# A change to a kernel

A Trainium2 kernel in Tile. Each change is traced through the code before it is run; then its result is given, and at the end why.

## The inputs

From the reference program:

~~~python
D_MODEL = 1024
BATCH = 1
SEQ = 512
DEPTH = 4
N_MIXERS = 4
N_CONV_LAYERS = (DEPTH + 3) // 4
N_HGRN_LAYERS = (DEPTH + 2) // 4
N_MLSTM_LAYERS = (DEPTH + 1) // 4
N_SB_LAYERS = DEPTH // 4
D_FF = 2816
FFN_CONV = 3
CONV_WIDTH = 31
HGRN_EXPAND = 128
HGRN_HEADS = D_MODEL // HGRN_EXPAND
HGRN_FDIM = HGRN_HEADS * HGRN_EXPAND
HGRN_VDIM = D_MODEL // HGRN_HEADS
HGRN_CHUNK = 32
MLSTM_INNER = 2 * D_MODEL
MLSTM_HEADS = 4
MLSTM_HDIM = MLSTM_INNER // MLSTM_HEADS
MLSTM_CONV = 4
MLSTM_QKV_BLOCK = 4
MLSTM_CHUNK = 64
SB_HEADS = 16
SB_HDIM = D_MODEL // SB_HEADS
SB_BLOCK = 128
DN_ALPHA = (2.0 * DEPTH) ** 0.25
DN_BETA = (8.0 * DEPTH) ** -0.25
LN_EPS = 1e-5
RMS_EPS = 1e-6
kernel_name = 'hybrid_interleaved_conditioned_trunk'
~~~

The reference program's inputs, by name, type and shape:

~~~text
x: float32 [1, 512, 1024]
c: float32 [1, 1024]
ada_w: float32 [4, 1024, 6144]
ada_b: float32 [4, 6144]
post_ln_g: float32 [4, 2, 1024]
post_ln_b: float32 [4, 2, 1024]
ffn_w_up: float32 [4, 1024, 5632]
ffn_conv_w: float32 [4, 3, 5632]
ffn_conv_b: float32 [4, 5632]
ffn_w_down: float32 [4, 2816, 1024]
cc_w_pw1: float32 [1, 1024, 2048]
cc_b_pw1: float32 [1, 2048]
cc_dw_w: float32 [1, 31, 1024]
cc_dw_b: float32 [1, 1024]
cc_ln_g: float32 [1, 1024]
cc_ln_b: float32 [1, 1024]
cc_w_pw2: float32 [1, 1024, 1024]
cc_b_pw2: float32 [1, 1024]
hg_lb_logits: float32 [4, 1024]
hg_w_in: float32 [1, 1024, 4096]
hg_norm_g: float32 [1, 128]
hg_w_out: float32 [1, 1024, 1024]
ml_w_up: float32 [1, 1024, 4096]
ml_conv_w: float32 [1, 4, 2048]
ml_conv_b: float32 [1, 2048]
ml_w_q: float32 [1, 512, 4, 4]
ml_w_k: float32 [1, 512, 4, 4]
ml_w_v: float32 [1, 512, 4, 4]
ml_w_gates: float32 [1, 6144, 8]
ml_b_gates: float32 [1, 8]
ml_norm_g: float32 [1, 2048]
ml_skip: float32 [1, 2048]
ml_w_down: float32 [1, 2048, 1024]
sb_w_qkv: float32 [1, 1024, 3072]
sb_w_out: float32 [1, 1024, 1024]
~~~

## The kernel

This version passes the check below. Parts that the changes do not touch are left out, as marked.

~~~python
import math
from contextlib import ExitStack, contextmanager
import numpy as np
import concourse.bass as bass
import concourse.tile as tile
from concourse import mybir
from concourse._compat import with_exitstack
F32 = mybir.dt.float32
F32R = mybir.dt.float32r
AF = mybir.ActivationFunctionType
ALU = mybir.AluOpType
PSUM = bass.MemoryType.PSUM
P = 128
D = 1024
T = 512
KD = D // P
NT = T // P
DEPTH = 4
D_FF = 2816
NF = D_FF // P
ALPHA = (2.0 * DEPTH) ** 0.25
LN_EPS = 1e-5
RMS_EPS = 1e-6
I32 = mybir.dt.int32
CONV_W = 31
CONV_G = 7
CONV_PE = 4 * CONV_G
HC = 32
QKS = 6
STEPS = dict(q0=-1.69, k0=-0.87, z0=-0.6, z1=-0.39, s0=-0.19, w0=0.2, s1=0.3, w1=0.5, m0=1.13)
# ... lines 31 to 36 stand in the diff
FB = 4
WBUFS = 3
TAIL = 3
HEAD = 3
C_CONVW, C_CONVB, C_ADAB, C_PG, C_PB, C_MIX = 0, 132, 176, 224, 240, 256
def pack_up(w):
    k, n = w.shape
    return w.reshape(k // P, P, n // P, P).transpose(2, 1, 0, 3).reshape(n // P, P, (k // P) * P)
def pack_down(w):
    k, n = w.shape
    a = w.reshape(k // (2 * P), 2, P, n // T, T)
    return a.transpose(3, 0, 2, 1, 4).reshape((n // T) * (k // (2 * P)), P, 2 * T)
def cols(v):
    return v.reshape(-1, P).T
def pack(inp):
    a = {k: np.asarray(v) for k, v in inp.items()}
# ... lines 53 to 55 left out
    o["ident"] = np.eye(P, dtype=np.float32)
    for i in range(DEPTH):
        o[f"ada{i}"] = a["ada_w"][i].T.reshape(48, P, D)
        mix = []
# ... lines 60 to 62 left out
        elif i == 1:
            mix = [cols(a["hg_lb_logits"].reshape(-1))]
        elif i == 2:
            mix = [cols(a["ml_conv_w"][0].reshape(-1)), cols(a["ml_conv_b"][0]), cols(a["ml_norm_g"][0]),
                   cols(a["ml_skip"][0])]
        par = np.concatenate(
            [cols(a["ffn_conv_w"][i].reshape(-1)), cols(a["ffn_conv_b"][i]), cols(a["ada_b"][i]),
             cols(a["post_ln_g"][i].reshape(-1)), cols(a["post_ln_b"][i].reshape(-1))] + mix, axis=1)
# ... lines 71 to 90 left out
    p_, f_ = np.arange(P)[:, None], np.arange(P)[None, :]
# ... lines 92 to 115 left out
class Trunk:
    def __init__(self, ctx, tc, ins, out):
        self.ctx, self.tc, self.nc, self.ins, self.out = ctx, tc, tc.nc, ins, out
        nc = self.nc
        E = ctx.enter_context
        self.const = E(tc.tile_pool(name="const", bufs=1))
        self.wp = E(tc.tile_pool(name="wp", bufs=2))
        self.xp = E(tc.tile_pool(name="xp", bufs=1))
        self.sp = E(tc.tile_pool(name="sp", bufs=2))
        self.ps = E(tc.tile_pool(name="ps", bufs=1, space=PSUM))
        self.psum(mm="012345", tr="67")
        self.ident = self.const.tile([P, P], F32, name="ident")
# ... lines 128 to 145 left out
        self.due = None
# ... lines 147 to 149 left out
    def psum(self, **tags):
        self.turn = {tag: [int(b) for b in banks] for tag, banks in tags.items()}
# ... lines 152 to 177 left out
        for _ in range(n):
# ... lines 179 to 184 left out
    def unit(self, w, u, name, gate=None, rowc=None, pool=None, bufs=WBUFS, prio=WPRIO):
        nc = self.nc
        pool = pool or self.wp
        with self.tc.high_priority(offset=prio):
            raw = self.wp.tile([P, D], F32, tag="raw", bufs=3, name=f"r_{name}_{u}")
            nc.sync.dma_start(out=raw, in_=w[u])
            if gate is not None:
                r = raw.rearrange("p (a c) -> p a c", a=2)
                gr = gate.rearrange("p (a c) -> p a c", a=1).broadcast_to([P, 2, T])
                if rowc is None:
                    nc.vector.tensor_tensor(out=r, in0=r, in1=gr, op=ALU.mult)
                else:
                    nc.vector.scalar_tensor_tensor(out=r, in0=r, scalar=rowc, in1=gr, op0=ALU.mult, op1=ALU.mult)
            return self.parts(raw, f"{name}_{u}", pool, bufs)
# ... lines 199 to 206 left out
    def bank(self, name, tag="mm"):
        b = self.turn[tag].pop(0)
        self.turn[tag].append(b)
        return self.ps.tile([P, T], F32, tag=f"bank{b}", name=name)
    @contextmanager
    def together(self, *ready):
        traced = self.nc.cur_bb.bb.instructions
        n = len(traced)
        with self.tc.manual_schedule(engines={mybir.EngineType.PE}), self.tc.high_priority(offset=GPRIO):
            yield
        first = next(z for z in self.nc.cur_bb.bb.instructions[n:] if type(z).__name__ == "InstMatmult")
        for r in ready:
            self.tc.add_manual_dep(first, r.ins.name, mybir.DependencyInfo(mybir.DependencyClass.Sync, mybir.DependencyReason.DATA),
                                   reason="together")
    def trbank(self, name):
        return self.bank(name, "tr")
    def up_mm(self, ps, hl, c0, c1, ks=range(KD)):
        n = 3 * ks[0]
        for k in ks:
            wh, wl = (z[:, k * P:(k + 1) * P] for z in hl)
            for a, b in ((wh, self.hh), (wh, self.hl), (wl, self.hh)):
                self.nc.tensor.matmul(ps[:, c0:c1], a, b[:, k, c0:c1], start=(n == 0), stop=(n == 3 * KD - 1))
                n += 1
    def up_head(self, w, us, name):
        hl = {}
        for u in us:
            hl[u] = self.unit(w, u, name)
            self.pre[u] = self.bank(f"p_{name}_{u}")
            self.up_mm(self.pre[u], hl[u], 0, T // 2)
        for u in us:
            self.up_mm(self.pre[u], hl[u], T // 2, T)
    def up(self, w, u, name, fills=1):
        if u in self.pre:
            ps = self.pre.pop(u)
        else:
            hl = self.unit(w, u, name)
            ps = self.bank(f"p_{name}_{u}")
            self.up_mm(ps, hl, 0, T)
        self.fill(fills)
        return ps
    def ring(self, pool, src, name, keep=False, slots=None):
        nc = self.nc
        memo = {}
        def act(k, h):
            key = k if keep else (k, h)
# ... lines 252 to 258 stand in the diff
                    nc.scalar.copy(ah, src[k])
                    nc.vector.tensor_tensor(out=al, in0=src[k], in1=ah.bitcast(F32), op=ALU.subtract)
                memo[key] = ah, al
            return memo[key]
        return act
    def down(self, w, nk, act, name, halves, evict, head=0, tail=0, gate=None, rowc=None, early=0, turn=None):
        npair = nk // 2
        def load(h, kp):
            return self.unit(w, h * npair + kp, name, None if gate is None else gate[:, h * T:(h + 1) * T], rowc)
        def mm(bank, h, t, kp, hl, first, last):
            for a in range(2):
                ah, al = act(2 * kp + a, h)
                ts_ = slice(t * P, (t + 1) * P)
                wh, wl = (z[:, a * T:(a + 1) * T] for z in hl)
                for n, (l, r) in enumerate(((ah, wh), (al, wh), (ah, wl))):
                    self.nc.tensor.matmul(bank, l[:, ts_], r, start=(kp == first and a == n == 0),
                                          stop=(kp == last and a == 1 and n == 2))
        if early:
            hls = [load(0, kp) for kp in range(early)]
            for t0 in (0, 2):
                banks = [self.bank(f"pe_{name}_{t0 + t}") for t in range(2)]
                for kp in range(early):
                    for t in range(2):
                        mm(banks[t], 0, t0 + t, kp, hls[kp], 0, early - 1)
                for t in range(2):
                    evict(0, t0 + t, banks[t], True)
            self.psum(**turn)
        for h in range(halves):
            banks = [self.bank(f"p_{name}_{h}_{t}") for t in range(NT)]
            k0 = early if h == 0 else 0
            nh = head if h == 0 else 0
            nt = tail if h == halves - 1 else 0
            end = npair - 1
            hls = [load(h, kp) for kp in range(k0, nh)]
            for t0 in (0, 2):
                for kp in range(k0, nh):
                    for t in (t0, t0 + 1):
                        mm(banks[t], h, t, kp, hls[kp], k0, end)
            for kp in range(max(nh, k0), npair - nt):
                hl = load(h, kp)
                for t in range(NT):
                    mm(banks[t], h, t, kp, hl, k0, end)
            hls = [load(h, kp) for kp in range(npair - nt, npair)]
            for t in range(NT):
# ... lines 303 to 308 stand in the diff
        gb = ep.tile([P, D], F32, name=f"gate{i}_{which}")
        if not (which == 1 and i):
            for q in range(2):
                dg = self.sp.tile([P, T], F32, tag="u", bufs=4, name=f"dg{i}_{which}_{q}")
                for j in range(4):
                    nc.vector.tensor_scalar(out=dg[:, j * P:(j + 1) * P], in0=self.ident,
                                            scalar1=gc[:, 4 * q + j:4 * q + j + 1], scalar2=None, op0=ALU.mult)
                ps = self.bank(f"gb{i}_{which}_{q}", tag)
                nc.tensor.matmul(ps, self.onesr.bitcast(F32), dg, start=True, stop=True)
                nc.scalar.copy(gb[:, q * T:(q + 1) * T], ps)
            return gb
        name = f"dg{i}_{which}"
        raw = self.wp.tile([P, D], F32, tag="raw", bufs=3, name=f"r_{name}")
        nc.vector.tensor_tensor(out=raw.rearrange("p (a c) -> p a c", a=KD),
                                in0=self.ident.rearrange("p (a c) -> p a c", a=1).broadcast_to([P, KD, P]),
                                in1=gc[:, 0:KD].rearrange("p (a c) -> p a c", c=1).broadcast_to([P, KD, P]), op=ALU.mult)
        hl = self.parts(raw, name)
        for q in range(2):
            ps = self.bank(f"gb{i}_{which}_{q}", tag)
            for z in range(2):
                nc.tensor.matmul(ps, self.onesr, hl[z][:, q * T:(q + 1) * T], start=(z == 0), stop=(z == 1))
            nc.scalar.copy(gb[:, q * T:(q + 1) * T], ps)
        return gb
    def post_rows(self, i, which, tile):
        nc = self.nc
        rows = []
        for n in ("png", "pnb"):
            r = tile(f"{n}{i}_{which}")
            nc.sync.dma_start(out=r, in_=self.ins[f"{n}{i}"][which:which + 1, :].broadcast_to([P, D]))
            rows.append(r)
        return rows
    def settle(self):
        nc = self.nc
        if self.due is None:
            return
        g, b = self.post_rows(*self.due, lambda n: self.wp.tile([P, D], F32, tag="raw", bufs=3, name=n))
        self.due = None
        for t in range(NT):
            nc.vector.tensor_tensor(out=self.X[t], in0=self.X[t], in1=g, op=ALU.mult)
            nc.vector.tensor_tensor(out=self.X[t], in0=self.X[t], in1=b, op=ALU.add)
    def mod_cols(self, i, which, prev):
        nc = self.nc
        ac = self.adac[i]
        sh = ac[:, (0 if which == 0 else 24):][:, :KD]
        sc = ac[:, (8 if which == 0 else 32):][:, :KD]
# ... lines 354 to 363 left out
    def new_h(self, name):
        self.hh = self.xp.tile([P, KD, T], F32R, tag="hh", name=f"hh_{name}")
        self.hl = self.xp.tile([P, KD, T], F32R, tag="hl", name=f"hl_{name}")
    def make_h(self, n, t, G, B, name):
        nc = self.nc
        ts_ = slice(t * P, (t + 1) * P)
        for q in range(2):
            ps = self.trbank(f"tr_{name}_{t}_{q}")
            for j in range(4):
                k = 4 * q + j
                nc.tensor.transpose(ps[:, j * P:(j + 1) * P], n[:, k * P:(k + 1) * P], self.ident)
            hf = self.sp.tile([P, 4, P], F32, tag="u", bufs=4, name=f"hf_{name}_{t}_{q}")
            for j in range(4):
                k = 4 * q + j
                if q == 0:
                    nc.scalar.activation(out=hf[:, j, :], in_=ps[:, j * P:(j + 1) * P], func=AF.Identity,
                                         scale=G[:, k:k + 1], bias=B[:, k:k + 1])
                else:
                    nc.vector.tensor_scalar(out=hf[:, j, :], in0=ps[:, j * P:(j + 1) * P], scalar1=G[:, k:k + 1],
                                            scalar2=B[:, k:k + 1], op0=ALU.mult, op1=ALU.add)
            hh = self.hh[:, 4 * q:4 * q + 4, ts_]
            nc.scalar.copy(hh, hf)
            (nc.gpsimd if q == 0 else nc.vector).tensor_tensor(out=self.hl[:, 4 * q:4 * q + 4, ts_], in0=hf,
                                                               in1=hh.bitcast(F32), op=ALU.subtract)
    def first_h(self, i, w=None, us=(), name=None):
        nc, tc = self.nc, self.tc
        G, B = self.mod_cols(i, 0, None)
        self.new_h("first")
        with tc.tile_pool(name="start", bufs=1, side="right", reuse_waits="tile") as st:
            hl = []
            for u in us:
                self.pre[u] = self.bank(f"p_{name}_{u}")
            for k in range(KD):
                self.ada_unit(st, 8)
                self.ada_unit(st, 8)
                ps = self.trbank(f"tr_first_{k}")
                for t in range(NT):
                    nc.tensor.transpose(ps[:, t * P:(t + 1) * P], self.X[t][:, k * P:(k + 1) * P], self.ident)
                hf = self.sp.tile([P, T], F32, tag="u", bufs=4, name=f"hf_first_{k}")
                nc.scalar.activation(out=hf, in_=ps, func=AF.Identity, scale=G[:, k:k + 1], bias=B[:, k:k + 1])
                nc.scalar.copy(self.hh[:, k, :], hf)
                nc.vector.tensor_tensor(out=self.hl[:, k, :], in0=hf, in1=self.hh[:, k, :].bitcast(F32), op=ALU.subtract)
                for n in range(min(k, len(us))):
                    self.up_mm(self.pre[us[n]], hl[n], 0, T, [k])
# ... lines 408 to 422 stand in the diff
            nc.vector.tensor_tensor(out=bias, in0=bias, in1=gate, op=ALU.mult)
            for t in range(NT):
                nc.vector.scalar_tensor_tensor(out=self.X[t], in0=self.X[t], scalar=ALPHA, in1=bias, op0=ALU.mult, op1=ALU.add)
            alpha = 1.0
        if nxt is not None:
            G, B = self.mod_cols(nxt[0], nxt[1], (i, which))
        st = {}
        begun = set()
        def evict(h, t, ps, partial=False):
            hs = slice(h * T, (h + 1) * T)
            a = 1.0 if (h, t) in begun else alpha
            if partial:
                begun.add((h, t))
                nc.vector.scalar_tensor_tensor(out=self.X[t][:, hs], in0=self.X[t][:, hs], scalar=a, in1=ps,
                                               op0=ALU.mult, op1=ALU.add)
                return
            if h == 0:
                st[t] = self.sp.tile([P, 2, 6], F32, tag="st", bufs=4, name=f"st_{name}_{t}")
            X = self.X[t]
            nc.vector.scalar_tensor_tensor(out=X[:, hs], in0=X[:, hs], scalar=a, in1=ps, op0=ALU.mult, op1=ALU.add)
            nc.vector.bn_stats(out=st[t][:, h, :], in_=X[:, hs])
            if h == 0:
                return
            mv = self.rstd(st[t], name + str(t))
            if nxt is None:
                for q in range(2):
                    hs = slice(q * T, (q + 1) * T)
                    nc.vector.scalar_tensor_tensor(out=X[:, hs], in0=X[:, hs], scalar=mv[:, 0:1], in1=pg[:, hs],
                                                   op0=ALU.subtract, op1=ALU.mult)
                    nc.vector.scalar_tensor_tensor(out=X[:, hs], in0=X[:, hs], scalar=mv[:, 2:3], in1=pb[:, hs],
                                                   op0=ALU.mult, op1=ALU.add)
                    nc.sync.dma_start(out=self.out[t * P:(t + 1) * P, hs], in_=X[:, hs])
                return
            self.normalise(X, X, mv, split=False)
            if t == 0:
                self.new_h(name)
            self.make_h(X, t, G, B, name)
        return gate, evict
    def rstd(self, st, name):
# ... lines 462 to 464 left out
        nc.vector.tensor_scalar(out=mv[:, 1:2], in0=mv[:, 1:2], scalar1=LN_EPS, scalar2=None, op0=ALU.add)
# ... lines 466 to 478 left out
    def conformer(self, nxt):
        nc, tc, ins = self.nc, self.tc, self.ins
# ... lines 481 to 488 left out
        with tc.tile_pool(name="cf", bufs=1, reuse_waits="tile") as op, ExitStack() as es, \
                tc.tile_pool(name="cd", bufs=1, space=bass.MemoryType.DRAM) as dr:
# ... lines 491 to 494 left out
            cf = es.enter_context(tc.tile_pool(name="cg", bufs=1, reuse_waits="tile"))
# ... lines 496 to 509 left out
            for j in range(KD):
                pa = self.up(ins["pw1"], j, "pw1", fills=1)
                pg = self.up(ins["pw1"], KD + j, "pw1", fills=2)
                sg = self.sp.tile([P, T], F32, tag="u", bufs=4, name=f"sg{j}")
# ... lines 514 to 528 left out
                for g in range(CONV_G):
                    for cb in range(4):
                        nc.tensor.matmul(pc[32 * cb:32 * cb + 32, :], lw[:, g * 4 + cb, :],
                                         R[:, cb, nd + 4 * g:nd + 4 * g + T], start=(g == 0), stop=(g == CONV_G - 1),
                                         tile_position=(0, 32 * cb))
# ... lines 534 to 543 left out
            cf = es.enter_context(tc.tile_pool(name="ch", bufs=1, reuse_waits="tile"))
# ... lines 545 to 548 left out
            us = []
# ... lines 550 to 553 left out
                v = cf.tile([P, T], F32, tag="us", bufs=3, name=f"cs{j}")
                nc.scalar.activation(out=v, in_=ps, func=AF.Silu, scale=lng(j), bias=lnb(j))
                us.append(v)
            bias = cf.tile([P, D], F32, name="bpw2")
            nc.sync.dma_start(out=bias, in_=ins["bpw2"].broadcast_to([P, D]))
            gate, evict = self.sub_end(cf, i, 0, nxt, bias)
            act = self.ring(cf, us, "cu", keep=True)
            self.down(ins["pw2"], KD, act, "pw2", 2, evict, tail=TAIL, gate=gate)
    def hgrn(self, nxt):
        nc, tc, ins = self.nc, self.tc, self.ins
        i = 1
        H = KD
        par = self.par[i]
        with tc.tile_pool(name="hg", bufs=1, reuse_waits="tile") as op, ExitStack() as es:
            og = [op.tile([P, T], F32, name=f"og{k}") for k in range(H)]
            ng = op.tile([P, 1], F32, name="hng")
            nc.sync.dma_start(out=ng, in_=ins["hng"])
            vs = es.enter_context(ExitStack())
            vp = vs.enter_context(tc.tile_pool(name="hv", bufs=1, side="right", reuse_waits="tile"))
            hp = es.enter_context(tc.tile_pool(name="hh", bufs=1, reuse_waits="tile"))
            rst = hp.tile([P, T], F32, name="rst")
            nc.sync.dma_start(out=rst, in_=ins["rst"])
            msk = vp.tile([P, P], I32, name="hmask")
            nc.sync.dma_start(out=msk, in_=ins["hmask"])
            S0 = vp.tile([P, P], F32, name="S0")
            nc.vector.memset(S0, 0.0)
            lg = [par[:, C_MIX + l * H:C_MIX + (l + 1) * H] for l in range(DEPTH)]
            lb = hp.tile([P, 8, H], F32, name="lb")
            mx, sm = lb[:, 4, :], lb[:, 5, :]
# ... lines 583 to 587 left out
            nc.scalar.activation(out=lb[:, 0:DEPTH, :], in_=lb[:, 0:DEPTH, :], func=AF.Exp)
            nc.vector.tensor_tensor(out=sm, in0=lb[:, 0, :], in1=lb[:, 1, :], op=ALU.add)
            for l in range(2, DEPTH):
                nc.vector.tensor_tensor(out=sm, in0=sm, in1=lb[:, l, :], op=ALU.add)
            nc.vector.reciprocal(out=sm, in_=sm)
            for l in range(i + 1):
                nc.vector.tensor_tensor(out=lb[:, l, :], in0=lb[:, l, :], in1=sm, op=ALU.mult)
            cum = lb[:, 6, :]
            nc.vector.tensor_copy(cum, lb[:, 0, :])
            for l in range(1, i + 1):
                nc.vector.tensor_tensor(out=cum, in0=cum, in1=lb[:, l, :], op=ALU.add)
            nc.vector.tensor_tensor(out=cum, in0=cum, in1=lb[:, 0, :], op=ALU.subtract)
            oml = lb[:, 7, :]
            nc.vector.tensor_scalar(out=oml, in0=cum, scalar1=-1.0, scalar2=1.0, op0=ALU.mult, op1=ALU.add)
            v = [[vp.tile([P, T], F32, tag="va", bufs=8, name=f"hv{t}_{h}") for h in range(2)] for t in range(NT)]
            def put_v(h, t, ps):
# ... lines 604 to 623 stand in the diff
                nc.scalar.activation(out=F, in_=F, func=AF.Identity, scale=oml[:, hd:hd + 1], bias=cum[:, hd:hd + 1])
# ... lines 625 to 642 stand in the diff
                bl, br = at(B, HC - 1), at(B, HC // 2 - 1)
                nc.vector.tensor_tensor(out=fl(2), in0=bl, in1=br, op=ALU.subtract)
                nc.vector.tensor_copy(fl(0), br)
                nc.vector.tensor_copy(fl(1), bl)
                nc.scalar.activation(out=ex, in_=ex, func=AF.Exp)
                QP, KP, QD, KD_ = wt("QP", hd), wt("KP", hd), wt("QD", hd), wt("KD", hd)
                nc.vector.tensor_tensor(out=c3(G), in0=c3(B), in1=bc(br), op=ALU.subtract)
                nc.scalar.activation(out=B, in_=G, func=AF.Exp)
                nc.vector.tensor_tensor(out=QP, in0=Q, in1=B, op=ALU.mult)
                nc.scalar.activation(out=F, in_=G, func=AF.Exp, scale=-1.0)
                nc.vector.tensor_tensor(out=KP, in0=K, in1=F, op=ALU.mult)
# ... lines 654 to 661 stand in the diff
                sT = wt("sT", hd)
                nc.vector.tensor_tensor(
                    out=sT.bitcast(I32).rearrange("p (b t) -> p b t", b=NT),
# ... lines 665 to 698 stand in the diff
                nc.vector.tensor_reduce(out=ms[:, 0:4], in_=sq.rearrange("p (b d) -> p b d", b=NT),
                                        axis=mybir.AxisListType.X, op=ALU.add)
# ... lines 701 to 745 stand in the diff
        H, DH, NM = 4, 512, 16
        par = self.par[i]
        cw = lambda tap, m: par[:, C_MIX + tap * NM + m:C_MIX + tap * NM + m + 1]
        cb, ngc, skc = ((lambda m, o=o: par[:, C_MIX + o + m:C_MIX + o + m + 1]) for o in (64, 80, 96))
        offs = [0, 512, 896, 1152]
        with tc.tile_pool(name="mx", bufs=1, reuse_waits="tile") as mp, \
                tc.tile_pool(name="md", bufs=1, space=bass.MemoryType.DRAM) as dr:
            xc = [mp.tile([P, T], F32, name=f"xc{m}") for m in range(NM)]
            with tc.tile_pool(name="ma", bufs=1, reuse_waits="tile") as ap:
                vd = [dr.tile([2, P, D], F32, name=f"mvd{h}") for h in range(H)]
                Sr = [ap.tile([P, 1280], F32, name=f"Sr{h}") for h in range(H)]
                self.psum(mm="012", at="34", sm="5", tr="67")
                self.up_head(ins["mup"], [0, 1, 2], "mup")
                self.turn["mm"] = [0, 1]
                tri = ap.tile([P, P], F32, name="tri")
# ... lines 761 to 770 left out
                pG = self.bank("mgates", "sm")
                cnt = [0] * 4
                def gate_mm(q, w, x):
                    nc.tensor.matmul(pG[32 * q:32 * q + 32, :], w, x, start=(cnt[q] == 0), stop=(cnt[q] == 7),
                                     tile_position=(0, 32 * q))
                    cnt[q] += 1
                def scores(hd, ys):
                    for sb in range(NT):
                        n = T - sb * P
                        ps = self.bank(f"ms{hd}_{sb}", "at")
                        for q in range(4):
                            c = q % 2 * T
                            xh, xl, yh, yl = ys[q // 2]
                            for k, (a, b) in enumerate(((yh, xh), (yh, xl), (yl, xh))):
# ... lines 785 to 790 left out
                gate = self.gate_rows(mp, i, 0)
                for hd in range(H):
# ... lines 793 to 796 left out
                    for q in range(4):
# ... lines 798 to 816 left out
                        qT, kT, B, vT = (bd[:, 32 + z * P:32 + (z + 1) * P] for z in range(4))
# ... lines 818 to 825 left out
                        if q % 2 == 0:
                            ys.append([ap.tile([P, w], F32R, tag=n, bufs=2, name=f"{n}{m}")
                                       for n, w in (("whi", D), ("wlo", D), ("ph", 1280), ("pl", 1280))])
                        xh, xl, yh, yl = (z[:, q % 2 * T:(q % 2 + 1) * T] for z in ys[-1])
                        wh, wl = (z[:, D + q % 2 * P:D + (q % 2 + 1) * P] for z in ys[-1][2:])
# ... lines 831 to 842 left out
                        vs = ap.tile([P, T], F32, tag="y", bufs=4, name=f"mvs{m}")
# ... lines 844 to 886 left out
                for hd in range(H):
# ... lines 888 to 916 left out
                    for t in range(NT):
                        pn = self.bank(f"mn{hd}_{t}", "at")
                        for sb in range(t + 1):
                            o = offs[sb] + (t - sb) * P
                            vh, vl = (z[:, sb % 2 * T:(sb % 2 + 1) * T] for z in vu[sb // 2])
# ... lines 922 to 935 left out
                    for q in range(4):
                        m = 4 * hd + q
                        nc.vector.tensor_scalar(out=xc[m], in0=xc[m], scalar1=skc(m), scalar2=None, op0=ALU.mult)
                        pt = self.trbank(f"mt{m}")
# ... lines 940 to 947 left out
            with tc.tile_pool(name="mb", bufs=1, reuse_waits="tile") as bp:
                self.psum(mm="012345", tr="67")
                gate, evict = self.sub_end(bp, i, 0, nxt, gate=gate)
                self.down(ins["mdn"], NM, self.ring(bp, xc, "mu"), "mdn", 2, evict, tail=TAIL, gate=gate)
    def stick(self, nxt):
        nc, tc, ins = self.nc, self.tc, self.ins
# ... lines 954 to 956 left out
        with tc.tile_pool(name="so", bufs=1, reuse_waits="tile") as op, ExitStack() as es:
            so = []
            kp = es.enter_context(tc.tile_pool(name="sk", bufs=1, reuse_waits="tile"))
            v = [kp.tile([P, D], F32, name=f"sv{t}") for t in range(NT)]
            last = []
# ... lines 962 to 979 left out
            gate = self.gate_rows(op, i, 0, "mm")
            free = [(kp, f"n{j}") for j in range(QKS)] + [(op, f"o{j}") for j in range(2 * KD)]
            def slot(name, keep=False):
                s = next(f for f in free if not keep or f[0] is op)
                free.remove(s)
                z = s[0].tile([P, T], F32R, tag=s[1], name=name)
                z_slot[name] = s
                return z
# ... lines 988 to 1007 left out
            def keys(p):
                ks, kx = ([slot(f"{n}{p}{hh}") for hh in range(2)] for n in ("sk", "sx"))
                pk = self.up(ins["sqk"], KD + p, "sqk")
# ... lines 1011 to 1065 left out
            def mix(p, av):
                po = self.bank(f"so{p}", "z")
                for sb in range(NT):
                    n = T - sb * P
                    for hh in range(2):
                        c = (2 * p + hh) * HD
                        nc.tensor.matmul(po[HD * hh:HD * hh + HD, sb * P:], v[sb][:, c:c + HD], av[hh][:, offs[sb]:offs[sb] + n],
                                         start=(sb == 0), stop=(sb == NT - 1), tile_position=(0, HD * hh))
                so.append([slot(f"so{z}{p}", True) for z in "hl"])
                nc.scalar.copy(so[p][0], po)
                nc.vector.tensor_tensor(out=so[p][1], in0=po, in1=so[p][0].bitcast(F32), op=ALU.subtract)
# ... lines 1077 to 1094 left out
            op = es.enter_context(tc.tile_pool(name="sf", bufs=1, reuse_waits="tile"))
            gate, evict = self.sub_end(op, i, 0, nxt, gate=gate)
            self.down(ins["swo"], KD, lambda k, h: so[k], "swo", 2, evict, tail=TAIL, gate=gate,
                      early=3, turn=dict(mm="012345", tr="67"))
    def ffn(self, i, nxt):
# ... lines 1100 to 1102 left out
        with tc.tile_pool(name=f"g{i}", bufs=1, reuse_waits="tile") as gp:
# ... lines 1104 to 1115 left out
            for j in range(NF):
                pg = self.up(up_w, j, f"f{i}")
                cg = conv(pg, j, "cg")
                pv = self.up(up_w, NF + j, f"f{i}", fills=2 if j < 4 else 1)
# ... lines 1120 to 1124 left out
                if j == NF - 4:
                    gate = self.gate_rows(gp, i, 1)
            self.flush(99, 0)
            self.apool = None
            gate, evict = self.sub_end(gp, i, 1, nxt, gate=gate)
            self.down(dn_w, NF, self.ring(gp, gs, f"gr{i}"), f"d{i}", 2, evict, tail=TAIL, gate=gate)
@with_exitstack
def trunk_kernel(ctx, tc, ins, out, layers=range(DEPTH), parts=("mix", "ffn")):
    k = Trunk(ctx, tc, ins, out)
    todo = [(i, w) for i in layers for w in (0, 1) if ("mix", "ffn")[w] in parts]
    started = set()
    for n, (i, w) in enumerate(todo):
        nxt = todo[n + 1] if n + 1 < len(todo) else None
# ... lines 1138 to 1141 left out
        if n == 0:
# ... lines 1143 to 1146 left out
            else:
                with tc.tile_pool(name="start", bufs=1, reuse_waits="tile") as st:
# ... lines 1149 to 1157 left out
def launch(inputs, **kw):
# ... lines 1159 to 1162 left out
    ins = {k: nc.dram_tensor(f"in_{k}_dram", v.shape, mybir.dt.from_np(v.dtype), kind="ExternalInput").ap()
# ... lines 1164 to 1171 left out
~~~

## The check

Each version is built for the chip and then run in the instruction-level simulator with its race detector on. The run must end, and the outputs must be finite and agree with the reference within bounds. A version can fail by a data race, a semaphore race, a deadlock, NaN or inf, wrong values, a read of memory that it has not written, or a refusal by the build. The simulator fills memory that was never written with NaN and refuses most reads of bytes that still belong to an earlier tile. Tile gives a tile its slot at its first write; tiles of one tag take their slots in the order in which the code first writes them, while other ready work may be reordered; a deadlock over slots is found when the kernel is built. The race detector takes semaphore waits and drains, with what follows from them, as order. Queue order serves between TensorE's matmuls and transposes, except in the row-tile case below; on another engine it does not order a compute instruction's write after an earlier compute instruction's read, whatever the distance. It also counts as data races, when nothing orders them, two engines on one PSUM bank and 32-partition quadrant, reads included; two matmuls from different row tiles of one tiling mode into one bank and quadrant; and two Pool instructions in which different Q7 cores both read or both write the same 16 partitions, the cores being counted from each operand's start partition. A wait on an engine's compute instruction covers its earlier compute instructions. Most reads of SBUF or PSUM bytes last written under another tensor's name are refused, padding included.

## Change 1, to the kernel above

~~~diff
--- before.py
+++ after.py
@@ -31,6 +31,11 @@
 ORD = (0, 1, 3, 2)
 WPRIO = 150
 GPRIO = 40
+HA = (1.5, 1.5, 2.5, 2.5, 3.5, 4.5)
+HB = (2.52, 3.52, 3.53, 4.9, 4.9, 5.9)
+HA_END = (1.5, 1.5, 2.5, 2.5, 3.5, 4.5)
+HB_END = (2.52, 3.52, 3.53, 4.9, 4.9)
+SB = 15
 QB = 3
 ZTB, SPB, SHB, SLB = 4, 2, 1, 1
 CB = 4
@@ -252,7 +257,7 @@
             if key not in memo:
                 with self.tc.high_priority(offset=WPRIO):
                     if slots:
-                        ah, al = slots[2 * k:2 * k + 2]
+                        ah, al = slots(k)
                     else:
                         ah = pool.tile([P, T], F32R, tag="ah", bufs=8, name=f"{name}h{k}_{h}")
                         al = pool.tile([P, T], F32R, tag="al", bufs=8, name=f"{name}l{k}_{h}")
@@ -303,6 +308,37 @@
                 for q, kp in enumerate(range(npair - nt, npair)):
                     mm(banks[t], h, t, kp, hls[q], k0, end)
                 evict(h, t, banks[t])
+    def down_early(self, w, nk, act, name, evict, gate=None, rowc=None, early=3):
+        npair = nk // 2
+        def load(h, kp):
+            return self.unit(w, h * npair + kp, name, None if gate is None else gate[:, h * T:(h + 1) * T], rowc)
+        def mm(bank, h, t, kp, hl, first, last):
+            for a in range(2):
+                ah, al = act(2 * kp + a, h)
+                ts_ = slice(t * P, (t + 1) * P)
+                wh, wl = (z[:, a * T:(a + 1) * T] for z in hl)
+                for n, (l, r) in enumerate(((ah, wh), (al, wh), (ah, wl))):
+                    self.nc.tensor.matmul(bank, l[:, ts_], r, start=(kp == first and a == n == 0),
+                                          stop=(kp == last and a == 1 and n == 2))
+        hls = [load(1, kp) for kp in range(early)]
+        for t in range(NT):
+            bank = self.bank(f"pe_{name}_{t}")
+            for kp in range(early):
+                mm(bank, 1, t, kp, hls[kp], 0, early - 1)
+            evict(1, t, bank, True)
+            yield
+        banks = [self.bank(f"p_{name}_0_{t}") for t in range(NT)]
+        for kp in range(early):
+            hl = load(0, kp)
+            for t in range(NT):
+                mm(banks[t], 0, t, kp, hl, 0, npair - 1)
+        hls = {(h, kp): load(h, kp) for kp in range(early, npair) for h in range(2)}
+        for t in range(NT):
+            for h in range(2):
+                bank = self.bank(f"p_{name}_1_{t}") if h else banks[t]
+                for kp in range(early, npair):
+                    mm(bank, h, t, kp, hls[h, kp], early if h else 0, npair - 1)
+                evict(h, t, bank)
     def gate_rows(self, ep, i, which, tag="tr"):
         nc = self.nc
         gc = self.adac[i][:, (16 if which == 0 else 40):]
@@ -408,15 +444,15 @@
                 if k < len(us):
                     hl.append(self.unit(w, us[k], name, pool=st, bufs=len(us), prio=0))
                     self.up_mm(self.pre[us[k]], hl[k], 0, T, range(k + 1))
-    def sub_end(self, ep, i, which, nxt, bias=None, gate=None):
+    def sub_end(self, ep, i, which, nxt, bias=None, gate=None, due=True):
         nc = self.nc
         name = f"{i}{which}"
-        assert self.due is None
+        assert self.due is None or not due
         if gate is None:
             gate = self.gate_rows(ep, i, which)
         if nxt is None:
             pg, pb = self.post_rows(i, which, lambda n: ep.tile([P, D], F32, name=n))
-        else:
+        elif due:
             self.due = i, which
         alpha = ALPHA
         if bias is not None:
@@ -604,20 +640,21 @@
                 nc.scalar.copy(v[t][h], ps)
             hid = lambda k, h: (self.hh[:, k, :], self.hl[:, k, :])
             self.down(ins["hv"], KD, hid, "hv", 2, put_v, head=HEAD)
-            self.psum(mm="01", sc="2", kv="34", sm="56", kz="7")
-            kz = self.bank("hkz", "kz")
-            nc.vector.memset(kz, 0.0)
+            self.psum(mm="01", sc="2", kv="3456", sm="7")
             def wt(tag, hd, bufs=2):
                 return hp.tile([P, T], F32, tag=tag, bufs=bufs, name=f"{tag}{hd}")
             NC = T // HC
             c3 = lambda ap: ap.rearrange("p (n c) -> p n c", c=HC)
             at = lambda ap, x: c3(ap)[:, :, x:x + 1]
             bc = lambda ap: ap.broadcast_to([P, NC, HC])
-            def project(hd):
+            pj, SG, run = {}, {}, {}
+            def project_q(hd):
                 pq = self.up(ins["hqf"], hd, "hqf", fills=0)
                 E, Q = wt("E", hd, 1), wt("Q", hd, QB)
                 nc.scalar.activation(out=E, in_=pq, func=AF.Sigmoid)
                 nc.vector.tensor_tensor(out=Q, in0=pq, in1=E, op=ALU.mult)
+                pj[hd] = Q,
+            def project_f(hd):
                 pf = self.up(ins["hqf"], H + hd, "hqf", fills=0)
                 F, K, G = wt("F", hd, QB), wt("K", hd, QB), wt("G", hd, QB)
                 nc.scalar.activation(out=F, in_=pf, func=AF.Sigmoid)
@@ -625,18 +662,18 @@
                 nc.scalar.activation(out=K, in_=F, func=AF.Copy, scale=-1.0, bias=1.0)
                 nc.vector.tensor_scalar(out=G, in0=F, scalar1=2.0 ** 60, scalar2=1.0, op0=ALU.mult, op1=ALU.min)
                 nc.vector.tensor_scalar(out=F, in0=F, scalar1=2.0 ** -60, scalar2=None, op0=ALU.max)
-                return Q, F, K, G
+                pj[hd] += F, K, G
             def open_gate(hd):
                 pg = self.up(ins["hg"], hd, "hg", fills=0)
-                SG = vp.tile([P, T], F32, tag="SG", bufs=2, name=f"SG{hd}")
-                act = nc.scalar.activation(out=SG, in_=pg, func=AF.Sigmoid)
-                nc.vector.tensor_tensor(out=SG, in0=pg, in1=SG, op=ALU.mult)
-                return SG, act
+                SG[hd] = vp.tile([P, T], F32, tag="SG", bufs=3, name=f"SG{hd}")
+                act = nc.scalar.activation(out=SG[hd], in_=pg, func=AF.Sigmoid)
+                nc.vector.tensor_tensor(out=SG[hd], in0=pg, in1=SG[hd], op=ALU.mult)
+                return act
             def decay(hd, Q, F, K, G):
                 nc.scalar.activation(out=F, in_=F, func=AF.Ln)
                 nc.scalar.activation(out=G, in_=G, func=AF.Ln)
                 nc.vector.tensor_tensor(out=F, in0=F, in1=G, op=ALU.add)
-                B = wt("B", hd)
+                B = wt("B", hd, 1)
                 nc.vector.tensor_tensor_scan(out=B, data0=rst, data1=F, initial=0.0, op0=ALU.mult, op1=ALU.add)
                 ex = hp.tile([P, 3, NC], F32, tag="ex", bufs=2, name=f"ex{hd}")
                 fl = lambda z: ex[:, z, :].rearrange("p (n c) -> p n c", c=1)
@@ -654,8 +691,14 @@
                 nc.vector.tensor_tensor(out=c3(KD_), in0=c3(KP), in1=bc(fl(2)), op=ALU.mult)
                 nc.vector.tensor_tensor(out=c3(QD), in0=c3(QP), in1=bc(fl(0)), op=ALU.mult)
                 return QP, KP, QD, KD_, ex[:, 1, :]
-            def mix(hd, QP, KP, QD, KD_, dec):
-                pS = self.bank(f"hS{hd}", "sc")
+            def mix(hd, stag, QP, KP, QD, KD_, dec):
+                pk = self.bank(f"hkz{hd}", "sc")
+                for b in range(NT):
+                    nc.tensor.transpose(pk[:, b * P:(b + 1) * P], KD_[:, b * P:(b + 1) * P], self.ident)
+                kt = wt("kt", hd, 1)
+                nc.scalar.copy(kt, pk)
+                yield
+                pS = self.bank(f"hS{hd}", stag)
                 for b in range(NT):
                     bs = slice(b * P, (b + 1) * P)
                     nc.tensor.matmul(pS[:, bs], KP[:, bs], QP[:, bs], start=True, stop=True)
@@ -665,34 +708,31 @@
                     in0=pS.bitcast(I32).rearrange("p (b t) -> p b t", b=NT),
                     in1=msk.rearrange("p (b t) -> p b t", b=1).broadcast_to([P, NT, P]), op=ALU.bitwise_and)
                 vh = [v[b][hd // 4][:, (hd % 4) * P:(hd % 4 + 1) * P] for b in range(NT)]
+                yield
+                pv = [self.bank(f"hkv{hd}_{r}", "kv") for r in range(4)]
+                for b in range(NT):
+                    bs = slice(b * P, (b + 1) * P)
+                    for r in range(4):
+                        if 4 * b + r < NC - 1:
+                            rs = slice(32 * r, 32 * r + 32)
+                            nc.tensor.matmul(pv[r][:, bs], kt[rs, bs], vh[b][rs, :], start=True, stop=True,
+                                             tile_position=(32 * r, 0))
+                Ss = [S0]
+                for n in range(NC - 1):
+                    Sn = hp.tile([P, P], F32, tag="S", bufs=SB, name=f"S{hd}_{n}")
+                    nc.vector.scalar_tensor_tensor(out=Sn, in0=Ss[n], scalar=dec[:, n:n + 1],
+                                                   in1=pv[n % 4][:, n // 4 * P:(n // 4 + 1) * P], op0=ALU.mult, op1=ALU.add)
+                    Ss.append(Sn)
+                yield
                 po = self.bank(f"ho{hd}", "sm")
                 for b in range(NT):
                     bs = slice(b * P, (b + 1) * P)
                     nc.tensor.matmul(po[:, bs], sT[:, bs], vh[b], start=(b == 0), stop=False)
-                S = S0
-                for b in range(NT):
-                    for r in range(4):
-                        n = 4 * b + r
-                        nc.tensor.matmul(kz[32 * r:32 * r + 32, r * P:(r + 1) * P], KD_[:, n * HC:(n + 1) * HC], self.ident,
-                                         start=True, stop=True, tile_position=(0, 32 * r))
-                    kt = wt("kt", f"{hd}_{b}")
-                    nc.scalar.copy(kt, kz)
-                    pv = self.bank(f"hkv{hd}_{b}", "kv")
-                    for r in range(4):
-                        nc.tensor.matmul(pv[:, r * P:(r + 1) * P], kt[:, r * P:(r + 1) * P], vh[b], start=True, stop=True)
-                    Ss = []
-                    for r in range(4):
-                        n = 4 * b + r
-                        Ss.append(S)
-                        if n < NC - 1:
-                            Sn = hp.tile([P, P], F32, tag="S", bufs=9, name=f"S{hd}_{n}")
-                            nc.vector.scalar_tensor_tensor(out=Sn, in0=S, scalar=dec[:, n:n + 1], in1=pv[:, r * P:(r + 1) * P],
-                                                           op0=ALU.mult, op1=ALU.add)
-                            S = Sn
-                    for r in range(4):
-                        n = 4 * b + r
-                        nc.tensor.matmul(po[32 * r:32 * r + 32, b * P:(b + 1) * P], QD[:, n * HC:(n + 1) * HC], Ss[r],
-                                         start=False, stop=(b == NT - 1), tile_position=(0, 32 * r))
+                yield
+                for n in range(NC):
+                    b, r = divmod(n, 4)
+                    nc.tensor.matmul(po[32 * r:32 * r + 32, b * P:(b + 1) * P], QD[:, n * HC:(n + 1) * HC], Ss[n],
+                                     start=False, stop=(b == NT - 1), tile_position=(0, 32 * r))
                 sq = wt("sT", f"sq{hd}")
                 nc.scalar.activation(out=sq, in_=po, func=AF.Square)
                 ms = hp.tile([P, 8], F32, tag="ms", bufs=2, name=f"ms{hd}")
@@ -701,45 +741,54 @@
                 nc.vector.tensor_scalar(out=ms[:, 0:4], in0=ms[:, 0:4], scalar1=1.0 / P, scalar2=RMS_EPS,
                                         op0=ALU.mult, op1=ALU.add)
                 nc.gpsimd.tensor_tensor(out=ms[:, 4:8], in0=ms[:, 0:4], in1=self.mhalf[:, 0:4], op=ALU.pow)
-                ob = wt("ob", hd, 2)
+                ob = wt("ob", hd, 1)
                 for b in range(NT):
                     nc.scalar.mul(ob[:, b * P:(b + 1) * P], po[:, b * P:(b + 1) * P], ms[:, 4 + b:5 + b])
-                return ob
-            def close(hd, ob, SG):
+                yield
                 pt = self.bank(f"hot{hd}", "sc")
                 for b in range(NT):
                     nc.tensor.transpose(pt[:, b * P:(b + 1) * P], ob[:, b * P:(b + 1) * P], self.ident)
-                nc.vector.tensor_tensor(out=og[hd], in0=pt, in1=SG, op=ALU.mult)
-            gate = self.gate_rows(op, i, 0, "mm")
-            for pr in range(H // 2):
-                heads = (2 * pr, 2 * pr + 1)
-                last = pr == H // 2 - 1
-                pj, sg = [], []
-                for hd in heads:
-                    pj.append(project(hd))
-                    if not last:
-                        sg.append(open_gate(hd))
-                if not last:
-                    with tc.issue_after(sg[-1][1].ins):
+                nc.vector.tensor_tensor(out=og[hd], in0=pt, in1=SG[hd], op=ALU.mult)
+                yield
+            def decays(pr, act):
+                if act is not None:
+                    with tc.issue_after(act.ins):
                         nc.scalar.preload_act_table_set("natural_log_exp_and_others")
-                dk = [decay(hd, *p) for hd, p in zip(heads, pj)]
-                obs = []
-                for n, hd in enumerate(heads):
-                    obs.append(mix(hd, *dk[n]))
-                    if not last:
-                        close(hd, obs[n], sg[n][0])
+                for hd in (2 * pr, 2 * pr + 1):
+                    run[hd] = mix(hd, "sc" if hd % 2 else "sm", *decay(hd, *pj.pop(hd)))
                 if pr == 1:
                     self.settle()
-                if last:
-                    for n, hd in enumerate(heads):
-                        close(hd, obs[n], open_gate(hd)[0])
-            vs.close()
-            rp = es.enter_context(tc.tile_pool(name="hr", bufs=1, side="right", reuse_waits="tile"))
-            gate, evict = self.sub_end(rp, i, 0, nxt, gate=gate)
-            free = [(tag, QB) for _ in range(QB) for tag in "QFKG"] + [("B", 2), ("B", 2), ("QP", 2), ("QP", 2)]
-            slot = lambda tag, n, name: hp.tile([P, T], F32R, tag=tag, bufs=n, name=name)
-            self.down(ins["hwo"], KD, self.ring(None, og, "ho", keep=True, slots=[slot(*f, f"hos{z}") for z, f in enumerate(free)]),
-                      "hwo", 2, evict, tail=TAIL, gate=gate, rowc=ng, early=3, turn=dict(mm="012345", tr="67"))
+            gate, evict = self.sub_end(op, i, 0, nxt, gate=self.gate_rows(op, i, 0, "mm"), due=False)
+            free = [(tag, QB) for _ in range(QB) for tag in "QFKG"] + [("QP", 2), ("QP", 2), ("KP", 2), ("KP", 2)]
+            slot = lambda k: [hp.tile([P, T], F32R, tag=tag, bufs=n, name=f"hos{k}{tag}") for tag, n in free[2 * k:2 * k + 2]]
+            dn = self.down_early(ins["hwo"], KD, self.ring(None, og, "ho", keep=True, slots=slot), "hwo", evict,
+                                 gate=gate, rowc=ng, early=3)
+            todo = []
+            last = {}
+            for pr in range(H // 2):
+                a, b = 2 * pr, 2 * pr + 1
+                end = pr == H // 2 - 1
+                us = [(project_q, a), (project_f, a), (open_gate, a), (project_q, b), (project_f, b), (open_gate, b)]
+                if end:
+                    us = us[:2] + us[3:5] + [us[2], us[5]]
+                for z, (fn, hd) in enumerate(us):
+                    todo.append((6 * pr + z, lambda fn=fn, hd=hd: last.update(x=fn(hd))))
+                d = 6 * pr + (4 if end else 6)
+                todo.append((d - 0.1, lambda pr=pr, end=end: decays(pr, None if end else last["x"])))
+                for hd, ts_ in ((a, HA_END if end else HA), (b, HB_END if end else HB)):
+                    for z, t in enumerate(ts_):
+                        todo.append((d + t + 0.001 * z, lambda hd=hd: next(run[hd])))
+            for t in range(NT):
+                todo.append((6 * H // 2 + t, lambda: next(dn)))
+            todo.sort(key=lambda x: x[0])
+            with tc.manual_schedule(engines={mybir.EngineType.PE}):
+                for _, fn in todo:
+                    fn()
+            self.due = i, 0
+            next(run[H - 1])
+            self.psum(mm="345601", tr="27")
+            for _ in dn:
+                pass
     def mlstm(self, nxt):
         nc, tc, ins = self.nc, self.tc, self.ins
         i = 2
~~~

### Trace

1. Hunks in order.
- Constants: `HA`, `HB`, `HA_END`, `HB_END` (step times), `SB = 15`.
- `ring`: `slots(k)` makes the pair inside `act`.
- `down_early`: a generator; tags `raw` and the `parts` tags (`bufs=WBUFS`), banks of `mm`.
- `sub_end`: flag `due`.
- `psum(mm="01", sc="2", kv="3456", sm="7")`; `kz` and its memset go; `project` splits in two.
- `SG` gets 3 slots, `B` gets 1.
- `mix` becomes a generator: transposes into `pk`, `kt` with 1 slot, `pS` on `stag`.
- Row-tiled matmuls into `pv[r]`, tag `S` with 15 slots, reordered `po` matmuls.
- `ob` gets 1 slot; `close` is merged; the `todo` list under a PE manual schedule; `vs.close()` and pool `hr` go; final `psum(mm="345601", tr="27")`.

2. Order of `todo`. `mix` has six yields: s0 `pk`/`kt`, s1 `pS`/`sT`, s2 `pv`/`S`, s3 `po`, s4 finish and `ob`, s5 `pt`/`og`. With times relative to `d` and the `0.001 * z` term: a.s0 1.500, a.s1 1.501, a.s2 2.502, a.s3 2.503, b.s0 2.520, a.s4 3.504, b.s1 3.521, b.s2 3.532, a.s5 4.505, b.s3 4.903, b.s4 4.904, b.s5 5.905. `d` is 6, 12, 18, and 22 for the last pair. b.s5 at `d + 5.905` follows the next `decays` at `d + 5.9`. For pr=2 `decays(3)` stands at 21.9, before head 4's s5 (22.505) and head 5's s3 to s5 (22.903, 22.904, 23.905). `6 * H // 2` is 24, so `next(dn)` runs at 24, 25, 26, 27. Head 7 has five timed steps plus `next(run[H - 1])`, six in all.

3. PSUM slots, one per bank tag. Is a bank asked for while its holder still waits on later code?
- Bank 7: `pS(a)` at 1.501 is read by the `sT` op at once; `po(a)` lives 2.503 to 3.504; `po(b)` 4.903 to 4.904. Across the tight pair: `po(5)` ends 22.904, `pS(6)` starts 23.501.
- Bank 2: `pk`, `pS(b)`, `pt` are each read within their own step.
- Banks 3 to 6: read by the `Sn` ops of the same step.
- Banks 0 and 1: the `up` results and the `pe_` banks are evicted in their step.
No bank is held across a later request.

4. SBUF tags in the mixer.
- `S`, 15 slots: head a makes 15 tiles at 2.502, read at 3.504; head b makes its 15 at 3.532. Head 5's are read at 22.904, head 6's are made at 24.502. The count fits exactly.
- `sT`, 2 slots, shared with `sq`: `sT(a)` is read at 2.503, `sq(a)` at 3.504, `sT(b)` made 3.521 and read 4.903, `sq(b)` 4.904. At most two are live.
- `ob`, 1 slot: `ob(a)` 3.504 to 4.505, `ob(b)` from 4.904; `ob(5)` is read at 23.905 and `ob(6)` is made at 25.504.
- `SG`, 3 slots: `SG6` is made at 22, while `SG4` (to 22.505) and `SG5` (to 23.905) live; `SG7` at 23 takes the slot of `SG4`. Three suffice.
- `Q`, `F`, `K`, `G`, 3 slots: `Q6` and `Q7` come after `decays(2)` at 17.9 has consumed heads 4 and 5.
- `QD`, 2 slots: `decays(3)` at 21.9 writes `QD6` into the slot of `QD4` (read 21.504) and `QD7` into the slot of `QD5`, whose reader is head 5's s4 at 22.904, later in the code. That s4 needs `S5` (made 21.532), the slot of `sq`, bank 7 and VectorE's `tensor_reduce`. The manual schedule names `engines={mybir.EngineType.PE}` only, and the PE work between 21.9 and 22.904 (`open_gate(6)`, a.s5, `po(5)`) does not need `QD7`. VectorE's other ready work can pass the waiting write, so no cycle follows from these lines.

5. New matmuls. `kt` after four full transposes holds, in block b, time rows 32r..32r+31 against the key dimension. `kt[rs, bs]` and `vh[b][rs, :]` both start at partition `32 * r`, matching `tile_position=(32 * r, 0)`. Each row tile r writes its own bank `pv[r]`, so no two row tiles share a bank. `Sn` reads `pv[n % 4]` block `n // 4`; n=14 is r=2, b=3, written since 14 < 15; n=15 is neither written nor read. In `po`, the first matmul with `start=True` clears the bits of the bank, and blocks 1 to 3 overwrite and set their bits, by the Trainium skill, "PSUM — Partial Sum Buffer". Nothing else writes bank 7 between s3 and s4, so the state matmuls accumulate.

6. Residual order. `evict(1, t, bank, True)` at 24 to 27 follows `self.settle()` in `decays(1)` at 11.9. It marks `begun`, so the final `evict(1, t)` uses `a = 1.0`, and `evict(0, t)` precedes it and creates `st[t]`. The early pairs kp 0..2 need `og[0..5]`; `og[5]` is written at 23.905, before 24. Ring slots for k=0..5 use 12 of the Q/F/K/G slots, all free after `decays(3)`. `QP` and `KP` slots for k=6, 7 are taken after head 7's s1.

7. Weight slots in the tail of `down_early`. `unit` passes `bufs=WBUFS`, 3, to `parts`; the body of `parts` is left out, but `TAIL = 3` and `HEAD = 3` agree with three live units. The early `hls` holds three from 24 to 27, and no `up` follows 23. Afterwards `load(0, kp)` is consumed per kp. The last `hls` has `range(3, 4)` times two halves: two units. Within three.

8. Banks in the tail. `mm="345601"` gives `banks` = 3, 4, 5, 6. The h=1 requests give 0 (t=0), 1 (t=1), 3 (t=2), 4 (t=3). Bank 3 was evicted at `evict(0, 0, ...)` and bank 4 at `evict(0, 1, ...)`, both earlier. `tr="27"` follows `pt(7)` and `po(7)`. Flags: h=0 starts at kp=0 and stops at kp=3; h=1 starts and stops at kp=3. `new_h` at t=0 follows the last reader of the old `hh`, `open_gate(7)`.

9. SBUF space, per partition. Pool `hh`: `S` grows from 9 to 15 slots of 512 B, +3 KiB; `B`, `kt` and `ob` each lose a 2 KiB slot, −6 KiB. Pool `hv`: `SG` +2 KiB. The net is −1 KiB. `hv` now stays open through the output projection, but the ring uses `hp` slots and `gate` lay in `op` during the mixer before, so the peak does not rise.

10. Removed waits. With `kz` goes its memset; `kt` is now fully written from `pk`, whose four transposes cover all 512 columns. `msk`, `S0` and `v` stay alive. Exp and Ln interleave with Sigmoid; the Trainium skill, "ScalarE: Activation LUTs", says the back end places a load before each activation that needs one, so this costs time only.

11. Weighing. No fault is certain from the printed lines. The riskiest places are the `QD7` write at 21.9, which waits for a reader placed later in the code, and the row-tiled matmuls. The first is closed by `manual_schedule(engines={mybir.EngineType.PE})` leaving VectorE free; if it did not close, the build would report a deadlock. The second is closed by `pv = [self.bank(f"hkv{hd}_{r}", "kv") for r in range(4)]`. The forecast is a pass.

Verdict before the run: it passes the check (chance of passing: 66 in 100).

### Result

The version passed the check.

## Why change 1 passed

A near version read memory that it had not written, or went out of bounds:

~~~text
RuntimeError: Attempt to read data for sbuf tensor og5_4737 (id: 680) accessed memory that's potentially conflicting with
  - g0_5_1842 (line 1153, id: 248)
~~~

From that version to this one:

~~~diff
--- before.py
+++ after.py
@@ -33,7 +33,7 @@
 GPRIO = 40
 HA = (1.5, 1.5, 2.5, 2.5, 3.5, 4.5)
-HB = (2.52, 4.52, 3.52, 5.5, 5.5, 6.5)
+HB = (2.52, 3.52, 3.53, 4.9, 4.9, 5.9)
 HA_END = (1.5, 1.5, 2.5, 2.5, 3.5, 4.5)
-HB_END = (2.52, 3.52, 3.52, 5.5, 5.5)
+HB_END = (2.52, 3.52, 3.53, 4.9, 4.9)
 SB = 15
 QB = 3
@@ -756,5 +756,5 @@
                         nc.scalar.preload_act_table_set("natural_log_exp_and_others")
                 for hd in (2 * pr, 2 * pr + 1):
-                    run[hd] = mix(hd, "sc" if hd == H - 1 else "sm", *decay(hd, *pj.pop(hd)))
+                    run[hd] = mix(hd, "sc" if hd % 2 else "sm", *decay(hd, *pj.pop(hd)))
                 if pr == 1:
                     self.settle()
~~~

The place that separates the two versions is the early start of `down_early`. Its first `next(dn)` stands at `6 * H // 2 + t` = 24 and runs kp 0..2, so `act` reads `og[0]` to `og[5]`. The deciding rule comes from the code: `todo.sort(key=lambda x: x[0])` fixes the order in which instructions are traced, and a read traced before its write has no producer to wait on. `og[5]` is written in the sixth step of head 5, at `d + t + 0.001 * z` with d = 18. The last entry of `HB`, 5.9, gives 23.905, just before 24. That entry keeps the kernel right.

The near version had 6.5 there, giving 24.505, after the first `next(dn)`. Its message names `og5_4737` read while the bytes still belonged to `g0_5_1842`: the simulator refuses such a read. The message does not name the reader; it is likely `nc.scalar.copy(ah, src[k])` with k = 5. `og[4]` is written at 22.505 in both versions, so only head 5 is exposed. In the kernel before the change, `self.down(ins["hwo"], ...)` was traced after every `close`. With `keep=True` the stale pair would be reused for every later matmul on k = 5, giving wrong values on a chip (not run).

The trace in hindsight. The forecast was right. Step 6 decided it: "`og[5]` is written at 23.905, before 24", with the times from step 2. Step 11 ranked `QD7` and the row-tiled matmuls as riskiest and left out this margin of 0.095, which is the one the near version broke. Step 7 rested on the left-out body of `parts`; step 4 rested on VectorE work passing the waiting `QD7` write; step 9 judged the peak without a full sum. The result settles these three for the build and the simulator: no slot deadlock, no refusal for space, no race reported. It settles nothing about the chip.

To carry over. Where a sorted list of times interleaves generators, compute the time of each tile's write and of its first read, above all at the last pairs where a later stage starts early, and check that the write sorts first.
